# A change to a kernel

A Trainium2 kernel in Tile. Each change is traced through the code before it is run; then its result is given, and at the end why.

## The inputs

From the reference program:

~~~python
D_MODEL = 1024
BATCH = 1
SEQ = 1024
DEPTH = 1
CHUNK = 64
EPS = 1e-6
ATTN_HEAD_DIM = 64
ATTN_WIDTH = D_MODEL // 2
ATTN_HEADS = ATTN_WIDTH // ATTN_HEAD_DIM
LEFT_CHUNKS = 8
BAND = (LEFT_CHUNKS + 1) * CHUNK
REL_CLIP = 128
N_REL = 2 * REL_CLIP + 1
DN_HEAD_DIM = 128
DN_WIDTH = D_MODEL - ATTN_WIDTH
DN_HEADS = DN_WIDTH // DN_HEAD_DIM
CONV_WIDTH = 4
MIX_WIDTH = ATTN_WIDTH + DN_WIDTH
IN_PROJ_WIDTH = 3 * ATTN_WIDTH + 4 * DN_WIDTH + 2 * DN_HEADS
PEER_HEADS = 8
PEER_KEY_DIM = 256
PEER_HALF = PEER_KEY_DIM // 2
N_KEYS = 128
N_EXPERTS = N_KEYS * N_KEYS
PEER_TOPK = 16
PEER_BLOCK = 128
kernel_name = "hymba_chunkattn_gdn_peer_adaln"
~~~

The reference program's inputs, by name, type and shape:

~~~text
x: float32 [1, 1024, 1024]
c: float32 [1, 1024]
w_ada: float32 [1, 1024, 6144]
b_ada: float32 [1, 6144]
norm1_gain: float32 [1, 1024]
w_in: float32 [1, 1024, 3592]
attn_q_gain: float32 [1, 64]
attn_k_gain: float32 [1, 64]
attn_rel_bias: float32 [1, 8, 257]
attn_out_gain: float32 [1, 512]
dn_conv_w: float32 [1, 4, 1536]
dn_a_log: float32 [1, 4]
dn_dt_bias: float32 [1, 4]
dn_out_gain: float32 [1, 128]
w_out: float32 [1, 1024, 1024]
norm2_gain: float32 [1, 1024]
peer_w_query: float32 [1, 1024, 2048]
peer_query_gain: float32 [1, 256]
peer_sub_keys_1: float32 [1, 128, 128]
peer_sub_keys_2: float32 [1, 128, 128]
peer_expert_down: float32 [1, 16384, 1024]
peer_expert_up: float32 [1, 16384, 1024]
~~~

## The kernel

This version passes the check below.

~~~python
from contextlib import ExitStack
import numpy as np
import concourse.bass as bass
import concourse.tile as tile
from concourse import mybir
from concourse._compat import with_exitstack
import concourse._compat as _compat
def _quiet(msg, *args, **kwargs):
    pass
_compat.warn_once_per_call_stack = _quiet
try:
    bass.log.warn_once_per_call_stack = _quiet
except Exception:
    pass
F = mybir.dt.float32
BF = mybir.dt.float16
R = mybir.dt.float32r
I32 = mybir.dt.int32
U32 = mybir.dt.uint32
AF = mybir.ActivationFunctionType
OP = mybir.AluOpType
AX = mybir.AxisListType
PSUM = bass.MemoryType.PSUM
P = 128
D = 1024
S = 1024
NT = S // P
KD = D // P
AH, AD = 8, 64
DH, DD = 4, 128
PH, TOPK, NK = 8, 16, 128
NSLOT = PH * TOPK
EPS = 1e-6
BIG = 1e30
DENSE = (2, 3, 4, 5)
FRONT = {0: [('d', 0), ('u', 0)], 1: [('d', 1)]}
LATE = [('u', 1, 1), ('d', 6), ('u', 6, 1), ('d', 7), ('u', 7)]
SPARSE = tuple(t for t in range(NT) if t not in DENSE)
CT = len(DENSE)
T = CT * P
SCN = 4
NROW = 3
NMORE = 4
RINGS = {'P': 4, 'D': 12, 'M': 4, 'O': 3, 'R': 2, 'G': 6}
XBUFS = {'P': 1, 'O': 2}
WBUFS = {'P': 4, 'O': 3}
STEP = 10000
PRI = {'P': -2000, 'D': -15000, 'M': -16000, 'O': -5000, 'R': 0, 'G': 5000, 'A': 60000, 'U': 59000, 'C': 2000000}
SPREAD = {('P', 0): 'PR', ('D', 0): 'DDO'}
LAYOUT = 'acc more upp rawp wd dn hc gp'
DBUFS = dict(acc=1, more=NMORE, wd=SCN + 1, upp=SCN, hc=1, gp=3, dn=2, rawp=3)
FIRST = {'P': 1000, 'D': 1000, 'M': 1000, 'O': 1000, 'R': 1000, 'G': 1000}
NEARP = 3000
ADAP = 5000
SHIFT = {}
SLOPE = {}
BANKS = dict(P=2, D=2, M=1, O=2, R=1)
GQ = 8
GROUPS = [[0], [1, 2], [3, 4], [5, 6], [7]]
STARTS = [0, 16, 24] + [32 + 4 * k for k in range(5)] + [52 + k for k in range(8)]
LEVELS = (1, 2, 4, 8, 16, 32, 64)
def constants():
    i = np.arange(P)
    m, n = i[:, None], i[None, :]
    parts = [m == n, m <= n, m > n, np.where(n >= m, 0.0, -BIG)]
    for s in LEVELS:
        parts.append((m // (2 * s) == n // (2 * s)) & ((m // s) % 2 == 0) & ((n // s) % 2 == 1))
    parts.append(np.broadcast_to(np.arange(TOPK), (P, TOPK)))
    parts.append(np.broadcast_to(np.asarray(STARTS), (P, TOPK)))
    parts.append(np.ones((P, 1)))
    parts.append(np.broadcast_to(np.arange(P), (P, P)))
    return np.concatenate([np.asarray(x, np.float32) for x in parts], axis=1)
def lay_out(inp):
    g = {k: np.asarray(v) for k, v in inp.items()}
    o = {}
    o["x"] = g["x"][0]
    o["c"] = g["c"].reshape(KD, P).T
    o["w_ada"] = g["w_ada"][0].reshape(4, 2, P, 3, 4, 2, 256).transpose(3, 5, 0, 2, 1, 4, 6)
    o["b_ada"] = g["b_ada"][0].reshape(3, 4, 512).transpose(1, 0, 2)
    o["norm1_gain"] = g["norm1_gain"][0].reshape(KD, P).T
    w = g["w_in"][0]
    o["w_in"] = w[:, :3584].reshape(KD, P, 14, 256).transpose(2, 1, 0, 3)
    o["w_ab"] = w[:, 3584:].reshape(KD, P, 8).transpose(1, 0, 2)
    o["qk_gain"] = np.stack([np.tile(g["attn_q_gain"][0], 2), np.tile(g["attn_k_gain"][0], 2)], axis=1)
    rb = g["attn_rel_bias"][0]
    at = np.clip(np.arange(P)[:, None] + 128 - np.arange(256)[None, :], -128, 128) + 128
    o["attn_rel_bias"] = rb[:, at].transpose(1, 0, 2)
    o["far_bias"] = np.broadcast_to(rb[:, 256], (P, AH))
    o["mix_gain"] = np.concatenate([g["attn_out_gain"][0].reshape(4, P).T,
                                    np.broadcast_to(g["dn_out_gain"][0][:, None], (P, 4))], axis=1)
    o["dn_conv_w"] = g["dn_conv_w"][0].reshape(4, 12, P).transpose(2, 1, 0)
    o["dn_a_log"] = np.broadcast_to(g["dn_a_log"][0], (P, DH))
    o["dn_dt_bias"] = np.broadcast_to(g["dn_dt_bias"][0], (P, DH))
    o["w_out"] = g["w_out"][0].reshape(KD, P, 4, 256).transpose(2, 1, 0, 3)
    o["norm2_gain"] = g["norm2_gain"][0].reshape(KD, P).T
    o["peer_w_query"] = g["peer_w_query"][0].reshape(KD, P, 8, 256).transpose(2, 1, 0, 3)
    o["peer_query_gain"] = g["peer_query_gain"][0].reshape(2, P).T
    o["peer_sub_keys"] = np.stack([g["peer_sub_keys_1"][0].T, g["peer_sub_keys_2"][0].T], axis=1)
    o["peer_expert_down"] = g["peer_expert_down"][0]
    o["peer_expert_down_t"] = g["peer_expert_down"][0].reshape(NK, NK, KD, P).transpose(0, 3, 2, 1)
    o["peer_expert_up"] = g["peer_expert_up"][0]
    o["shape_consts"] = constants()
    return {k: np.ascontiguousarray(v) for k, v in o.items()}
@with_exitstack
def hybrid_layer(ctx, tc, a, out):
    nc = tc.nc
    V, A_, PE, G, SP = nc.vector, nc.scalar, nc.tensor, nc.gpsimd, nc.sync
    cpool = ctx.enter_context(tc.tile_pool(name="cpool", bufs=1))
    rows = ctx.enter_context(tc.tile_pool(name="rows", bufs=NROW))
    apool = ctx.enter_context(tc.tile_pool(name="apool", bufs=2))
    keep = ctx.enter_context(tc.tile_pool(name="keep", bufs=3))
    fx = ctx.enter_context(ExitStack())
    pools_ = {}
    for n in "ROKMDP":
        pools_[n] = fx.enter_context(tc.tile_pool(name="lane" + n, bufs=1))
    fpool = pools_["K"]
    pools_["G"] = pools_["R"]
    banks = {n: fx.enter_context(tc.tile_pool(name="banks" + n, bufs=BANKS[n], space=PSUM)) for n in "ROMDP"}
    banks["G"] = banks["R"]
    cur = ["P"]
    spread, turn = [""], [0]
    where = {}
    def lane(name, base, f, *args, tile_=None):
        keep_ = cur[0], tc.cur_priority
        cur[0], tc.cur_priority = name, where.get((name, base), base)
        spread[0] = SPREAD.get((name, tile_), "")
        r = f(*args)
        where[name, base] = tc.cur_priority
        cur[0], tc.cur_priority = keep_
        spread[0] = ""
        return r
    def mm():
        tags = spread[0] or cur[0]
        turn[0] += 1
        return banks[tags[turn[0] % len(tags)]].tile([P, 512], F, name="mm", tag="mm")
    def lt(shape, dt, name, bufs, tag=None):
        return pools_[cur[0][0]].tile(list(shape), dt, name=name, tag=(tag or name) + cur[0], bufs=bufs)
    def rg(shape=(P, 512), dt=F):
        return lt(shape, dt, "rg", RINGS[cur[0]])
    def x4(name, shape=(P, D), dt=F):
        return lt(shape, dt, name, XBUFS[cur[0]], "x")
    def sm(n):
        return lt([P, n], F, f"s{n}", 4)
    def wtile(name):
        return lt([P, 4, 256], F, name, WBUFS[cur[0]], "w")
    rows_ = lambda t: slice(t * P, (t + 1) * P)
    def const(name, shape, pool=fpool, src=None):
        t = pool.tile(list(shape), F, name=name)
        SP.dma_start(t, a[name] if src is None else src)
        return t
    cT = const("c", [P, KD])
    g1T = const("norm1_gain", [P, KD])
    g2T = const("norm2_gain", [P, KD], pools_["O"])
    NL = len(LEVELS)
    kr = pools_["R"].tile([P, 2 * TOPK + 1 + P], F, name="kr")
    SP.dma_start(kr, a["shape_consts"][:, (4 + NL) * P:])
    ones_col = kr[:, 2 * TOPK:2 * TOPK + 1]
    ident = cpool.tile([P, P], F, name="ident")
    SP.dma_start(ident, a["shape_consts"][:, 0:P])
    sc = fpool.tile([P, KD], F, name="sc")
    A_.activation(sc, cT, AF.Silu)
    def load_w(name, n):
        ws = []
        for hf in range(2):
            w = wtile("w")
            SP.dma_start(w, a[name][n][:, 4 * hf:4 * hf + 4])
            ws += [w[:, k, :] for k in range(4)]
        return ws
    last = []
    def ada_bank(b):
        ps = mm()
        modr, bada = rg(), rg()
        for g in range(4):
            SP.dma_start(bada[32 * g:32 * g + 1], a["b_ada"][g:g + 1, b])
        for c in range(2):
            for kk in range(4):
                for k2 in range(2):
                    w = wtile("w")
                    last[:] = [SP.dma_start(w, a["w_ada"][b, c, kk][:, k2]).ins]
                    k = 2 * kk + k2
                    for q in range(4):
                        PE.matmul(ps[32 * q:32 * q + 1, c * 256:c * 256 + 256], sc[:, k:k + 1], w[:, q, :],
                                  start=(k == 0), stop=(k == KD - 1), skip_group_check=True)
        for q in range(4):
            r = slice(32 * q, 32 * q + 1)
            V.tensor_tensor(modr[r, :], ps[r, :], bada[r, :], OP.add)
        return modr
    def cols(dst, q0, modr, gain=None):
        for n in range(2):
            ps = mm()
            r = slice(32 * (q0 + n), 32 * (q0 + n) + 1)
            for j in range(4):
                PE.matmul(ps[:, j:j + 1], modr[r, j * P:(j + 1) * P], ones_col[r, :], start=True, stop=True,
                          skip_group_check=True)
            h = slice(4 * n, 4 * n + 4)
            if gain is None:
                V.tensor_copy(dst[:, h], ps[:, 0:4])
            else:
                V.scalar_tensor_tensor(dst[:, h], ps[:, 0:4], 1.0, gain[:, h], op0=OP.add, op1=OP.mult)
    sh1, a1 = (fpool.tile([P, KD], F, name=n) for n in ("sh1", "a1"))
    sh2, a2 = (pools_["O"].tile([P, KD], F, name=n) for n in ("sh2", "a2"))
    gated = tc.dram_tile([2, D], F, name="gated")
    modr = ada_bank(0)
    first_loads = last[0]
    cols(sh1, 0, modr)
    cols(a1, 2, modr, g1T)
    def store_row(dst, q0, modr):
        for n in range(2):
            r = slice(32 * (q0 + n), 32 * (q0 + n) + 1)
            SP.dma_start(gated[dst:dst + 1, n * 512:(n + 1) * 512], modr[r, :])
    def gate_row(dst, which, cs=slice(0, D)):
        SP.dma_start(dst, gated[which:which + 1, cs].to_broadcast([P, cs.stop - cs.start]))
        return dst
    def ada_rest():
        modr = ada_bank(1)
        store_row(0, 0, modr)
        cols(sh2, 2, modr)
        yield
        modr = ada_bank(2)
        cols(a2, 0, modr, g2T)
        store_row(1, 2, modr)
        yield
    kc = fpool.tile([P, 3 * P], F, name="kc")
    SP.dma_start(kc, a["shape_consts"][:, P:4 * P])
    upto_m, after_m, causal = (kc[:, n * P:(n + 1) * P] for n in range(3))
    level = []
    for n in range(NL):
        raw = pools_["M"].tile([P, P], F, name="lraw", tag="lraw", bufs=1)
        SP.dma_start(raw, a["shape_consts"][:, (4 + n) * P:(5 + n) * P])
        level.append(fpool.tile([P, P], BF, name=f"level{n}"))
        V.tensor_copy(level[n], raw)
    tab16 = pools_["R"].tile([P, 2, TOPK], BF, name="tab16")
    iota_n = pools_["R"].tile([P, P], BF, name="iota_n")
    V.tensor_copy(iota_n, kr[:, 2 * TOPK + 1:])
    V.tensor_copy(tab16, kr[:, 0:2 * TOPK].rearrange("p (a b) -> p a b", a=2))
    ones_sq = fpool.tile([P, P], F, name="ones_sq")
    V.memset(ones_sq, 1.0)
    wab = const("w_ab", [P, KD, 8])
    qkg = const("qk_gain", [P, 2])
    V.tensor_scalar(qkg[:, 0:1], qkg[:, 0:1], AD ** -0.5, None, op0=OP.mult)
    neard = tc.dram_tile([P, AH, 256], F, name="neard")
    farb = const("far_bias", [P, AH])
    mixg = const("mix_gain", [P, KD])
    convw = const("dn_conv_w", [P, 12, 4])
    alog = const("dn_a_log", [P, DH])
    dtb = const("dn_dt_bias", [P, DH])
    qgain = const("peer_query_gain", [P, 2], pools_["O"])
    skT = const("peer_sub_keys", [P, 2, NK], pools_["O"])
    def near_bias():
        for p in range(4):
            near = rg((P, 2, 256))
            SP.dma_start(near, a["attn_rel_bias"][:, 2 * p:2 * p + 2])
            for h in range(2):
                V.tensor_scalar(near[:, h, :], near[:, h, :], farb[:, 2 * p + h:2 * p + h + 1], None, op0=OP.subtract)
            V.memset(near[0:64, :, 192:256], -BIG)
            SP.dma_start(neard[:, 2 * p:2 * p + 2], near)
            yield
    farm = fpool.tile([P, 384], F, name="farm")
    V.memset(farm, 0.0)
    V.memset(farm[64:128, 0:64], -BIG)
    na = fpool.tile([P, DH], F, name="na")
    A_.activation(na, alog, AF.Exp)
    V.tensor_scalar(na, na, -1.0, None, op0=OP.mult)
    def rsqrt(ss, n, scale):
        m, t = sm(n), sm(n)
        y = sm(n)
        V.tensor_scalar(m, ss, scale, EPS, op0=OP.mult, op1=OP.add)
        V.tensor_scalar(y.bitcast(I32), m.bitcast(I32), 1, None, op0=OP.logical_shift_right)
        V.tensor_scalar(y.bitcast(I32), y.bitcast(I32), -1.0, 1597463007.0, op0=OP.mult, op1=OP.add)
        for _ in range(3):
            V.scalar_tensor_tensor(t, y, -0.5, y, op0=OP.mult, op1=OP.mult)
            V.tensor_tensor(t, t, m, OP.mult)
            V.scalar_tensor_tensor(y, t, 1.5, y, op0=OP.add, op1=OP.mult)
        return y
    def b3(ap, n):
        return ap[:, :, None].to_broadcast([P, ap.shape[1], n])
    def v3(t, h):
        return t.rearrange("p (h d) -> p h d", h=h)
    def transpose4(src):
        ps = mm()
        for n in range(4):
            PE.transpose(ps[:, n * P:(n + 1) * P], src[:, n * P:(n + 1) * P], ident)
        return ps
    Sst = [fpool.tile([P, 512], F, name=f"state{n}") for n in range(2)]
    V.memset(Sst[0], 0.0)
    hist = fpool.tile([P, 12, 3], F, name="hist")
    V.memset(hist, 0.0)
    bgall = fpool.tile([P, NT, 8], F, name="bgall")
    ROUTE = {}
    x1d = tc.dram_tile([S, D], F, name="x1d")
    h2d = tc.dram_tile([S, D], F, name="h2d")
    h2Td = tc.dram_tile([CT, P, KD, P], F, name="h2Td")
    gd = tc.dram_tile([CT * 8, 2, P, 64, 16], F, name="gd")
    rec = tc.dram_tile([7, NT, P, 512], F, name="rec")
    QB, KB, VB, ZB, QA, KA, VA = range(7)
    def natural(hT, tiles, name, blk):
        ps = {t: mm() for t in tiles}
        for hf in range(2):
            w = load_w(name, 2 * blk + hf)
            for tt, t in enumerate(tiles):
                for k in range(KD):
                    PE.matmul(ps[t][:, hf * 256:hf * 256 + 256], hT[:, k, tt * P:(tt + 1) * P], w[k],
                              start=(k == 0), stop=(k == KD - 1), skip_group_check=True)
        return ps
    def transposed(hT, W, name, blk, n):
        per = 512 // W
        w = ps = None
        for c in range(n):
            if c % 2 == 0:
                w = load_w(name, (blk * n + c) // 2)
            if c % per == 0:
                ps = mm()
            for k in range(KD):
                PE.matmul(ps[:, (c % per) * W:(c % per + 1) * W], w[k][:, (c % 2) * P:(c % 2 + 1) * P], hT[:, k, :W],
                          start=(k == 0), stop=(k == KD - 1), skip_group_check=True)
            if c % per == per - 1:
                yield c - per + 1, per, ps
    def sumsq_heads(ps, h, ss=None):
        sq = rg()
        A_.activation(sq, ps, AF.Square)
        ss = sm(h) if ss is None else ss
        V.tensor_reduce(ss, v3(sq, h), AX.X, OP.add)
        return ss
    def norm_T(x, hT, tt, gain, shift):
        ss = sm(1)
        ss2 = sm(2)
        for q in range(2):
            junk = rg()
            A_.activation(junk, x[:, q * 512:(q + 1) * 512], AF.Square, accum_out=ss2[:, q:q + 1])
        V.tensor_tensor(ss, ss2[:, 0:1], ss2[:, 1:2], OP.add)
        r = rsqrt(ss, 1, 1.0 / D)
        xn = x
        A_.activation(xn, x, AF.Copy, scale=r)
        for q in range(2):
            ps = transpose4(xn[:, q * 512:(q + 1) * 512])
            for j in range(4):
                k = 4 * q + j
                A_.activation(hT[:, k, tt * P:(tt + 1) * P], ps[:, j * P:(j + 1) * P], AF.Identity,
                              bias=shift[:, k:k + 1], scale=gain[:, k:k + 1])
    def project(tiles):
        n = len(tiles)
        W = n * P
        hT = lt([P, KD, 256], F, "hT", 1)
        for tt, t in enumerate(tiles):
            x = x4("x")
            SP.dma_start(x, a["x"][rows_(t)])
            norm_T(x, hT, tt, a1, sh1)
            yield
        for tt, t in enumerate(tiles):
            ps = mm()
            for k in range(KD):
                PE.matmul(ps[:, 0:8], hT[:, k, tt * P:(tt + 1) * P], wab[:, k, :], start=(k == 0),
                          stop=(k == KD - 1))
            bg = bgall[:, t, :]
            e = sm(8)
            t8 = sm(8)
            v4 = sm(4)
            V.tensor_copy(bg[:, 0:4], ps[:, 0:4])
            V.tensor_tensor(bg[:, 4:8], ps[:, 4:8], dtb, OP.add)
            V.scalar_tensor_tensor(t8, bg, -1.0, bg, op0=OP.mult, op1=OP.min)
            A_.activation(e, t8, AF.Exp)
            V.tensor_scalar(v4, bg[:, 0:4], 0.0, None, op0=OP.min)
            A_.activation(v4, v4, AF.Exp)
            V.tensor_scalar(t8[:, 0:4], e[:, 0:4], 1.0, None, op0=OP.add)
            V.tensor_scalar(t8[:, 4:8], e[:, 4:8], 2.0, None, op0=OP.add)
            V.reciprocal(t8, t8)
            V.tensor_tensor(bg[:, 0:4], v4, t8[:, 0:4], OP.mult)
            z, z2, acc = sm(4), sm(4), sm(4)
            V.tensor_tensor(z, e[:, 4:8], t8[:, 4:8], OP.mult)
            V.tensor_tensor(z2, z, z, OP.mult)
            V.tensor_scalar(acc, z2, 1.0 / 17, None, op0=OP.mult)
            for m in (15, 13, 11, 9, 7, 5, 3):
                V.scalar_tensor_tensor(acc, acc, 1.0 / m, z2, op0=OP.add, op1=OP.mult)
            V.scalar_tensor_tensor(acc, acc, 1.0, z, op0=OP.add, op1=OP.mult)
            V.tensor_scalar(v4, bg[:, 4:8], 0.0, None, op0=OP.max)
            V.scalar_tensor_tensor(acc, acc, 2.0, v4, op0=OP.mult, op1=OP.add)
            V.tensor_tensor(bg[:, 4:8], acc, na, OP.mult)
            yield
        for blk in range(3):
            cvs = []
            for c0, per, ps in transposed(hT, W, "w_in", 3 + blk, 4):
                raw = lt([P, 524], F, "raw", 2)
                raw = raw[:, :per * (W + 3)].rearrange("p (a b) -> p a b", a=per)
                ch = slice(blk * 4 + c0, blk * 4 + c0 + per)
                V.tensor_copy(raw[:, :, 0:3], hist[:, ch, :])
                A_.activation(raw[:, :, 3:3 + W], v3(ps, per), AF.Copy)
                V.tensor_copy(hist[:, ch, :], raw[:, :, W:W + 3])
                for cc in range(per):
                    ch = blk * 4 + c0 + cc
                    cv = lt([P, 256], F, "cv", 4)
                    A_.activation(cv[:, :W], raw[:, cc, 0:W], AF.Copy, scale=convw[:, ch, 0:1])
                    for j in range(1, 4):
                        V.scalar_tensor_tensor(cv[:, :W], raw[:, cc, j:j + W], convw[:, ch, j:j + 1], cv[:, :W],
                                               op0=OP.mult, op1=OP.add)
                    A_.activation(cv[:, :W], cv[:, :W], AF.Silu)
                    cvs.append(cv)
                yield
            os_, ss = [], sm(4 * n)
            for tt, t in enumerate(tiles):
                ps = mm()
                for cc in range(4):
                    PE.transpose(ps[:, cc * P:(cc + 1) * P], cvs[cc][:, tt * P:(tt + 1) * P], ident)
                o = rg()
                if blk < 2:
                    A_.activation(o, ps, AF.Copy)
                    sumsq_heads(o, DH, ss[:, 4 * tt:4 * tt + 4])
                    os_.append(o)
                else:
                    V.tensor_tensor(v3(o, DH), v3(ps, DH), b3(bgall[:, t, 0:4], DD), OP.mult)
                    SP.dma_start(rec[VB, t], o)
                yield
            if blk < 2:
                r = rsqrt(ss, 4 * n, 1.0)
                if blk == 0:
                    V.tensor_scalar(r, r, DD ** -0.5, None, op0=OP.mult)
                for tt, t in enumerate(tiles):
                    o = os_[tt]
                    V.tensor_tensor(v3(o, DH), v3(o, DH), b3(r[:, 4 * tt:4 * tt + 4], DD), OP.mult)
                    SP.dma_start(rec[(QB, KB)[blk], t], o)
                yield
        for blk in range(3):
            ps_ = natural(hT, tiles, "w_in", blk)
            if blk < 2:
                qs_, ss = [], sm(8 * n)
                for tt, t in enumerate(tiles):
                    qs_.append(rg())
                    A_.activation(qs_[tt], ps_[t], AF.Copy)
                    sumsq_heads(qs_[tt], AH, ss[:, 8 * tt:8 * tt + 8])
                r = rsqrt(ss, 8 * n, 1.0 / AD)
                yield
            ps_ = [ps_.pop(t) for t in tiles] if blk == 2 else None
            for tt, t in enumerate(tiles):
                if blk == 2:
                    d = rg()
                    A_.activation(d, ps_[tt], AF.Copy)
                else:
                    qn = qs_[tt]
                    V.tensor_tensor(v3(qn, AH), v3(qn, AH), b3(r[:, 8 * tt:8 * tt + 8], AD), OP.mult)
                    pt = transpose4(qn)
                    d = qn
                    A_.activation(d, pt, AF.Copy, scale=qkg[:, blk:blk + 1])
                SP.dma_start(rec[(QA, KA, VA)[blk], t], d)
                yield
        ps_ = natural(hT, tiles, "w_in", 6)
        for tt, t in enumerate(tiles):
            zs = rg()
            A_.activation(zs, ps_[t], AF.Silu)
            SP.dma_start(rec[ZB, t], zs)
            yield
    def attention(t, mixT):
        m0 = max(0, 4 - t)
        nk = 5 - m0
        oa = rg()
        for p in range(4):
            cs = slice(p * P, (p + 1) * P)
            kv = lt([P, 11, P], F, "kv", 1)
            SP.dma_start(kv[:, 0, :], rec[QA, t][:, cs])
            for n, kind in ((1, KA), (6, VA)):
                SP.dma_start(kv[:, n + m0:n + 5, :],
                             rec[kind, t - 4 + m0:t + 1, :, cs].rearrange("m p c -> p m c"))
            near = lt([P, 2, 256], F, "near", 1)
            SP.dma_start(near, neard[:, 2 * p:2 * p + 2])
            ss_, rs = [], sm(2)
            for hh in range(2):
                hp = slice(hh * 64, hh * 64 + 64)
                s = lt([P, 640], F, "sx", 2)
                init = BIG
                for lo, hi, bias in ((m0, 3, farm[:, min(m0, 2) * P:]), (max(m0, 3), 5, near[:, hh, (max(m0, 3) - 3) * P:])):
                    if lo >= hi:
                        continue
                    ps = mm()
                    PE.matmul(ps[:, :(hi - lo) * P], kv[hp, 0, :],
                              kv[hp, 1 + lo:1 + hi, :].rearrange("p m c -> p (m c)"), start=True, stop=True,
                              skip_group_check=True)
                    mf = sm(1)
                    V.tensor_tensor_reduce(s[:, lo * P:hi * P], ps[:, :(hi - lo) * P], bias, -1.0, init, OP.add,
                                           OP.min, accum_out=mf)
                    init = mf
                A_.activation(s[:, m0 * P:], s[:, m0 * P:], AF.Exp, bias=mf, scale=-1.0, accum_out=rs[:, hh:hh + 1])
                ss_.append(s)
            yield
            blocks = [(hh, m) for hh in range(2) for m in range(m0, 5)]
            PT = {}
            for b0 in range(0, len(blocks), 4):
                part = blocks[b0:b0 + 4]
                pt = mm()
                for n, (hh, m) in enumerate(part):
                    PE.transpose(pt[:, n * P:(n + 1) * P], ss_[hh][:, m * P:(m + 1) * P], ident)
                d = rg()
                A_.activation(d[:, :len(part) * P], pt[:, :len(part) * P], AF.Copy)
                for n, bm in enumerate(part):
                    PT[bm] = d[:, n * P:(n + 1) * P]
            po = mm()
            for hh in range(2):
                for m in range(m0, 5):
                    PE.matmul(po[:, hh * 64:hh * 64 + 64], PT[hh, m], kv[:, 6 + m, hh * 64:hh * 64 + 64],
                              start=(m == m0), stop=(m == 4), skip_group_check=True)
            V.reciprocal(rs, rs)
            V.tensor_tensor(v3(oa[:, cs], 2), v3(po[:, 0:P], 2), b3(rs, AD), OP.mult)
            yield
        junk = rg()
        ss = sm(1)
        A_.activation(junk, oa, AF.Square, accum_out=ss)
        r = rsqrt(ss, 1, 1.0 / 512)
        A_.activation(oa, oa, AF.Copy, scale=r)
        ps = transpose4(oa)
        for j in range(4):
            A_.activation(mixT[:, j, :], ps[:, j * P:(j + 1) * P], AF.Copy, scale=mixg[:, j:j + 1])
        yield
    def heads(f):
        ps = mm()
        for h in range(DH):
            f(ps[:, h * P:(h + 1) * P], slice(h * P, (h + 1) * P))
        return ps
    def copy(ps, scale=1.0):
        d = rg()
        A_.activation(d, ps, AF.Copy, scale=scale)
        return d
    def mul(eng, d, s, w):
        eng.tensor_tensor(v3(d, DH), v3(s, DH), w, OP.mult)
    def tri(ap):
        return ap[:, None, :].to_broadcast([P, DH, P])
    def delta(t, mixT):
        bg = bgall[:, t, :]
        beta, g = bg[:, 0:4], bg[:, 4:8]
        S0, S1 = Sst[t % 2], Sst[(t + 1) % 2]
        qn, kn, vb = rg(), rg(), rg()
        for d, kind in ((kn, KB), (qn, QB), (vb, VB)):
            SP.dma_start(d, rec[kind, t])
        ug = rg()
        V.tensor_tensor(v3(ug, DH), tri(upto_m), b3(g, P), OP.mult)
        ps = mm()
        for n, lhs in enumerate((upto_m, after_m, ones_sq)):
            PE.matmul(ps[:, 4 * n:4 * n + 4], lhs, g, start=True, stop=True, skip_group_check=True)
        e3 = lt([P, 12], F, "e3", 2)
        A_.activation(e3, ps[:, 0:12], AF.Exp)
        ps = mm()
        PE.matmul(ps, after_m, ug, start=True, stop=True)
        dec = ug
        V.tensor_tensor(v3(dec, DH), v3(ps, DH), tri(causal), OP.add)
        A_.activation(dec, dec, AF.Exp)
        kb = rg()
        mul(V, kb, kn, b3(beta, DD))
        kT = copy(transpose4(kn))
        kbT = copy(transpose4(kb))
        yield
        LT = rg()
        ps = heads(lambda o, h: PE.matmul(o, kT[:, h], kbT[:, h], start=True, stop=True, skip_group_check=True))
        V.tensor_tensor(LT, ps, dec, OP.mult)
        U = rg()
        V.tensor_tensor(v3(U, DH), v3(LT, DH), tri(level[0]), OP.mult)
        V.scalar_tensor_tensor(v3(U, DH), v3(U, DH), -1.0, tri(ident), op0=OP.mult, op1=OP.add)
        T_ = copy(transpose4(U))
        yield
        AT = rg()
        side = iter(delta_side(kb, qn, kn, e3, kT, AT, dec))
        for n in range(1, NL):
            C = rg()
            V.tensor_tensor(v3(C, DH), v3(LT, DH), tri(level[n]), OP.mult)
            Xm = copy(heads(lambda o, h: PE.matmul(o, C[:, h], T_[:, h], start=True, stop=True,
                                                   skip_group_check=True)))
            next(side, None)
            if n < NL - 1:
                p2 = heads(lambda o, h: PE.matmul(o, U[:, h], Xm[:, h], start=True, stop=True,
                                                  skip_group_check=True))
                V.tensor_tensor(T_, T_, p2, OP.subtract)
            p3 = heads(lambda o, h: PE.matmul(o, Xm[:, h], U[:, h], start=True, stop=True, skip_group_check=True))
            V.tensor_tensor(U, U, p3, OP.subtract)
            yield
        qgT = QG.pop()
        wT = copy(heads(lambda o, h: PE.matmul(o, kb[:, h], U[:, h], start=True, stop=True,
                                               skip_group_check=True)), scale=-1.0)
        def f(o, h):
            PE.matmul(o, U[:, h], vb[:, h], start=True, stop=False, skip_group_check=True)
            PE.matmul(o, wT[:, h], S0[:, h], start=False, stop=True, skip_group_check=True)
        vn = copy(heads(f))
        yield
        zs = rg()
        SP.dma_start(zs, rec[ZB, t])
        pk = heads(lambda o, h: PE.matmul(o, kn[:, h], vn[:, h], start=True, stop=True, skip_group_check=True))
        for h in range(DH):
            hs = slice(h * P, (h + 1) * P)
            V.scalar_tensor_tensor(S1[:, hs], S0[:, hs], e3[:, 8 + h:9 + h], pk[:, hs], op0=OP.mult, op1=OP.add)
        def f(o, h):
            PE.matmul(o, qgT[:, h], S0[:, h], start=True, stop=False, skip_group_check=True)
            PE.matmul(o, AT[:, h], vn[:, h], start=False, stop=True, skip_group_check=True)
        ps = heads(f)
        ob = copy(ps)
        ss = sumsq_heads(ob, DH)
        r = rsqrt(ss, DH, 1.0 / DD)
        V.tensor_tensor(v3(ob, DH), v3(ob, DH), b3(r, DD), OP.mult)
        V.tensor_tensor(ob, ob, zs, OP.mult)
        yield
        ps = transpose4(ob)
        A_.activation(mixT[:, 4:8, :], v3(ps, 4), AF.Copy, scale=mixg[:, 4:5])
        yield
    QG = []
    def scale4(d, w):
        for h in range(DH):
            hs = slice(h * P, (h + 1) * P)
            A_.activation(d[:, hs], d[:, hs], AF.Copy, scale=w[:, h:h + 1])
    def delta_side(kb, qn, kn, e3, kT, AT, dec):
        qT = copy(transpose4(qn))
        ps = heads(lambda o, h: PE.matmul(o, kT[:, h], qT[:, h], start=True, stop=True, skip_group_check=True))
        V.tensor_tensor(AT, ps, dec, OP.mult)
        yield
        scale4(qn, e3[:, 0:4])
        yield
        QG.append(copy(transpose4(qn)))
        yield
        scale4(kb, e3[:, 0:4])
        yield
        scale4(kn, e3[:, 4:8])
        yield
    def output(tiles, mixT):
        W = len(tiles) * P
        xs = []
        for t in tiles:
            xs.append(x4("x1"))
            SP.dma_start(xs[-1], a["x"][rows_(t)])
        for nb in range(2):
            ps_ = natural(mixT, tiles, "w_out", nb)
            cs = slice(nb * 512, (nb + 1) * 512)
            g1 = rg()
            gate_row(g1, 0, cs)
            for t, x in zip(tiles, xs):
                tmp = rg()
                V.tensor_tensor(tmp, ps_[t], g1, OP.mult)
                V.tensor_tensor(x[:, cs], x[:, cs], tmp, OP.add)
            yield
        h2T = lt([P, KD, 256], F, "h2T", 1)
        for tt, (t, x) in enumerate(zip(tiles, xs)):
            SP.dma_start(x1d[rows_(t)], x)
            norm_T(x, h2T, tt, a2, sh2)
            yield
            own = h2T[:, :, tt * P:(tt + 1) * P]
            if t in DENSE:
                SP.dma_start(h2Td[DENSE.index(t)], own)
            else:
                h2 = x4("h2")
                for q in range(2):
                    ps = mm()
                    for j in range(4):
                        PE.transpose(ps[:, j * P:(j + 1) * P], own[:, 4 * q + j, :], ident)
                    A_.activation(h2[:, q * 512:(q + 1) * 512], ps, AF.Copy)
                SP.dma_start(h2d[rows_(t)], h2)
            yield
            TOP[t] = (lt([P, 16, TOPK], F, "v12", 2), lt([P, 16, TOPK], U32, "i12", 2), lt([P, PH], F, "ssq", 2))
        for blk in range(4):
            for c0, per, ps in transposed(h2T, W, "peer_w_query", blk, 4):
                q, sq = rg(), rg()
                A_.activation(sq, ps, AF.Square)
                for c in range(2):
                    A_.activation(q.rearrange("p (a c w) -> p a c w", c=2, w=W)[:, :, c, :],
                                  ps.rearrange("p (a c w) -> p a c w", c=2, w=W)[:, :, c, :], AF.Copy,
                                  scale=qgain[:, c:c + 1])
                yield
                pairs = [(blk * 2 + c0 // 2 + a_, tt) for a_ in range(per // 2) for tt in range(len(tiles))]
                def part(src, n, c):
                    a_, tt = divmod(n, len(tiles))
                    at = (2 * a_ + c) * W + tt * P
                    return src[:, at:at + P]
                pq = mm()
                for n in range(2):
                    for c in range(2):
                        PE.matmul(pq[:, n:n + 1], part(sq, n, c), ones_col, start=(c == 0), stop=(c == 1),
                                  skip_group_check=True)
                for n, (hd, tt) in enumerate(pairs):
                    V.tensor_copy(TOP[tiles[tt]][2][:, hd:hd + 1], pq[:, n:n + 1])
                ps = mm()
                for n in range(2):
                    for c in range(2):
                        PE.matmul(ps[:, (2 * n + c) * P:(2 * n + c + 1) * P], part(q, n, c), skT[:, c, :], start=True,
                                  stop=True, skip_group_check=True)
                sc_ = copy(ps)
                for n, (hd, tt) in enumerate(pairs):
                    for c in range(2):
                        m = 2 * n + c
                        top16(sc_[:, m * P:(m + 1) * P], P, TOP[tiles[tt]][0][:, 2 * hd + c, :],
                              TOP[tiles[tt]][1][:, 2 * hd + c, :])
                    yield
    def top16(src, width, vals, idx):
        wk = lt([P, P], F, "wk", 2)
        V.max(vals[:, 0:8], src)
        V.max_index(idx[:, 0:8], vals[:, 0:8], src)
        V.match_replace(wk[:, :width], vals[:, 0:8], src, -3e38)
        V.max(vals[:, 8:16], wk[:, :width])
        V.max_index(idx[:, 8:16], vals[:, 8:16], wk[:, :width])
    TOP = {}
    def choose(t):
        v12, i12, ssq = TOP.pop(t)
        NC_ = 60
        v1 = v12.rearrange("p (h c) k -> p h c k", c=2)[:, :, 0, :]
        v2 = v12.rearrange("p (h c) k -> p h c k", c=2)[:, :, 1, :]
        cand = rg((P, 512))[:, :PH * NC_].rearrange("p (h n) -> p h n", h=PH)
        for c0, a0, na_, nb in ((0, 0, 1, 16), (16, 1, 2, 8), (32, 3, 5, 4), (52, 8, 8, 1)):
            V.tensor_tensor(cand[:, :, c0:c0 + na_ * nb].rearrange("p h (a b) -> p h a b", b=nb),
                            v1[:, :, a0:a0 + na_, None].to_broadcast([P, PH, na_, nb]),
                            v2[:, :, None, 0:nb].to_broadcast([P, PH, na_, nb]), OP.add)
        tv = lt([P, PH, TOPK], F, "tv", 1)
        pos = lt([P, PH, TOPK], U32, "pos", 1)
        yield
        for h in range(PH):
            top16(cand[:, h, :], NC_, tv[:, h, :], pos[:, h, :])
            if h % 2:
                yield
        i16 = lt([P, 16, TOPK], BF, "i16", 1)
        V.tensor_copy(i16, i12)
        i16 = i16.rearrange("p (h c) k -> p h c k", c=2)
        d1 = lt([P, PH, TOPK], BF, "d1", 1)
        V.tensor_copy(d1[:, :, 0:1], i16[:, :, 0, 0:1])
        V.tensor_tensor(d1[:, :, 1:], i16[:, :, 0, 1:], i16[:, :, 0, 0:TOPK - 1], OP.subtract)
        pf, pb, m7, m3, b_ = (lt([P, PH, TOPK], BF, n, 1) for n in ("pf", "pb", "m7", "m3", "b_"))
        pw = lt([P, PH, TOPK], U32, "pw", 1)
        V.tensor_copy(pf, pos)
        V.tensor_scalar(pw, pos, 7, None, op0=OP.bitwise_and)
        V.tensor_copy(m7, pw)
        V.tensor_scalar(pw, pos, 3, None, op0=OP.bitwise_and)
        V.tensor_copy(m3, pw)
        V.scalar_tensor_tensor(b_, pf, 16.0, pf, op0=OP.is_lt, op1=OP.mult)
        V.scalar_tensor_tensor(pb, pf, 16.0, m7, op0=OP.is_ge, op1=OP.mult)
        V.tensor_tensor(b_, b_, pb, OP.add)
        V.tensor_tensor(m7, m3, m7, OP.subtract)
        V.scalar_tensor_tensor(pb, pf, 32.0, m7, op0=OP.is_ge, op1=OP.mult)
        V.tensor_tensor(b_, b_, pb, OP.add)
        V.scalar_tensor_tensor(pb, pf, 52.0, m3, op0=OP.is_ge, op1=OP.mult)
        V.tensor_tensor(b_, b_, pb, OP.subtract)
        yield
        e12 = lt([P, 2, PH, TOPK], F, "e12", 1)
        full = [P, PH, TOPK, TOPK]
        for half in range(2):
            for h4 in (slice(0, 4), slice(4, 8)):
                oh = rg((P, 1024), BF).rearrange("p (h s k) -> p h s k", h=4, s=TOPK)
                src, tb, op = (pf, tab16[:, 1], OP.is_ge) if half == 0 else (b_, tab16[:, 0], OP.is_equal)
                V.tensor_tensor(oh.rearrange("p h s k -> p (h s) k"),
                                src[:, h4].rearrange("p h s -> p (h s)")[:, :, None].to_broadcast([P, 64, TOPK]),
                                tb[:, None, :].to_broadcast([P, 64, TOPK]), op)
                for h in range(4):
                    w = d1[:, h4.start + h] if half == 0 else i16[:, h4.start + h, 1]
                    V.tensor_tensor(oh[:, h], oh[:, h], w[:, None, :].to_broadcast([P, TOPK, TOPK]), OP.mult)
                o3 = oh.rearrange("p h s k -> p (h s) k")
                V.tensor_tensor(o3[:, :, 0:8], o3[:, :, 0:8], o3[:, :, 8:16], OP.add)
                V.tensor_tensor(o3[:, :, 0:4], o3[:, :, 0:4], o3[:, :, 4:8], OP.add)
                V.tensor_tensor(o3[:, :, 0:2], o3[:, :, 0:2], o3[:, :, 2:4], OP.add)
                V.tensor_tensor(e12[:, half, h4].rearrange("p h s -> p (h s)")[:, :, None], o3[:, :, 0:1],
                                o3[:, :, 1:2], OP.add)
            yield
        r = rsqrt(ssq, PH, 1.0 / 256)
        if t in SPARSE:
            gt = keep.tile([P, PH, TOPK], F, name="gt", tag="gt")
        else:
            gt = lt([P, PH, TOPK], F, "gd", 2)
        V.tensor_tensor(gt, tv, tv[:, :, 0:1].to_broadcast([P, PH, TOPK]), OP.subtract)
        V.tensor_tensor(gt, gt, b3(r, TOPK), OP.mult)
        A_.activation(gt, gt, AF.Exp)
        gs = sm(8)
        V.tensor_reduce(gs, gt, AX.X, OP.add)
        V.reciprocal(gs, gs)
        V.tensor_tensor(gt, gt, b3(gs, TOPK), OP.mult)
        if t in DENSE:
            GATE[t] = e12, gt
            return
        idf = lt([P, PH, TOPK], F, "idf", 1)
        V.scalar_tensor_tensor(idf, e12[:, 0], 128.0, e12[:, 1], op0=OP.mult, op1=OP.add)
        idx = keep.tile([P, NSLOT], I32, name="idx", tag="idx")
        V.tensor_copy(idx, idf.rearrange("p h s -> p (h s)"))
        ROUTE[t] = (idx, gt.rearrange("p h s -> p (h s)"))
        yield
    GATE = {}
    def gates_dense(t):
        e12, gt = GATE.pop(t)
        ps = mm()
        for n, src in enumerate((e12[:, 0], e12[:, 1], gt)):
            PE.transpose(ps[:, n * P:(n + 1) * P], src.rearrange("p h s -> p (h s)"), ident)
        keys = lt([P, 2, P], BF, "gkeys", 1)
        V.tensor_copy(keys, ps[:, 0:2 * P].rearrange("p (a b) -> p a b", a=2))
        parts = lt([P, 2, P], F, "gparts", 1)
        V.tensor_scalar(parts[:, 0, :], ps[:, 2 * P:3 * P], 16384.0, None, op0=OP.mult)
        ghalf = lt([P, P], BF, "ghalf", 1)
        V.tensor_copy(ghalf, parts[:, 0, :])
        V.tensor_tensor(parts[:, 1, :], parts[:, 0, :], ghalf, OP.subtract)
        for blk in range(8):
            stg = lt([P, P, 16], F, "stg", 1)
            for q in range(2):
                n0 = blk * 16 + q * GQ
                oh1, oh2, whi, wlo = (rg((P, GQ * P), BF).rearrange("p (n i) -> p n i", n=GQ) for _ in range(4))
                for oh, key in ((oh1, 0), (oh2, 1)):
                    V.tensor_tensor(oh, iota_n[:, None, :].to_broadcast([P, GQ, P]),
                                    keys[:, key, n0:n0 + GQ, None].to_broadcast([P, GQ, P]), OP.is_equal)
                for h in range(GQ // 4):
                    ps = mm()
                    for j in range(4):
                        n = 4 * h + j
                        for m, w in enumerate((whi, wlo)):
                            A_.activation(w[:, n, :], oh2[:, n, :], AF.Copy, scale=parts[:, m, n0 + n:n0 + n + 1])
                            PE.matmul(ps[:, j * P:(j + 1) * P], w[:, n, :], oh1[:, n, :], start=(m == 0),
                                      stop=(m == 1), skip_group_check=True)
                    c0 = GQ * q + 4 * h
                    A_.activation(stg[:, :, c0:c0 + 4], ps.rearrange("p (n i) -> p i n", i=P), AF.Copy,
                                  scale=2.0 ** -14)
                yield
            for hf in range(2):
                SP.dma_start(gd[DENSE.index(t) * 8 + blk, hf], stg[:, hf * 64:hf * 64 + 64, :])
    pools = [rows] * NROW
    def row_tile(name):
        pools.append(pools.pop(0))
        return pools[-1].tile([P, D], F, name=name, tag="row")
    def down(t):
        idx, gt = ROUTE[t]
        h2 = apool.tile([P, D], F, name="h2a", tag="xa", bufs=1)
        SP.dma_start(h2, h2d[rows_(t)])
        act = apool.tile([P, NSLOT], F, name="act", tag="act", bufs=2)
        for j in range(NSLOT):
            r = row_tile("row")
            G.indirect_dma_start(out=r, out_offset=None, in_=a["peer_expert_down"],
                                 in_offset=bass.IndirectOffsetOnAxis(ap=idx[:, j:j + 1], axis=0))
            V.tensor_tensor_reduce(r, r, h2, 1.0, 0.0, OP.mult, OP.add, accum_out=act[:, j:j + 1])
            yield
        A_.activation(act, act, AF.Gelu)
        V.tensor_tensor(act, act, gt, OP.mult)
        ROUTE[t] = (idx, act)
        yield
    def up(t):
        idx, w = ROUTE.pop(t)
        y = apool.tile([P, D], F, name="y", tag="ya", bufs=1)
        for j in range(NSLOT):
            row = row_tile("row")
            G.indirect_dma_start(out=row, out_offset=None, in_=a["peer_expert_up"],
                                 in_offset=bass.IndirectOffsetOnAxis(ap=idx[:, j:j + 1], axis=0))
            if j == 0:
                V.tensor_scalar(y, row, w[:, 0:1], None, op0=OP.mult)
            else:
                V.scalar_tensor_tensor(y, row, w[:, j:j + 1], y, op0=OP.mult, op1=OP.add)
            yield
        x1 = row_tile("x1a")
        SP.dma_start(x1, x1d[rows_(t)])
        g2 = gate_row(row_tile("g2a"), 1)
        for c in range(2):
            cs = slice(c * 512, (c + 1) * 512)
            V.tensor_tensor(g2[:, cs], y[:, cs], g2[:, cs], OP.mult)
            V.tensor_tensor(x1[:, cs], x1[:, cs], g2[:, cs], OP.add)
        SP.dma_start(out[rows_(t)], x1)
        yield
    def dense():
        cx = ExitStack()
        dp = {}
        for n in LAYOUT.split():
            if n.startswith("pad"):
                V.memset(cx.enter_context(tc.tile_pool(name="pad", bufs=1)).tile([P, int(n[3:])], F, name="pad")[:, 0:1], 0.0)
                continue
            dp[n] = cx.enter_context(tc.tile_pool(name=n, bufs=DBUFS[n]))
        acc, wd, upp, hc, gp, dn, rawp = (dp[n] for n in ("acc", "wd", "upp", "hc", "gp", "dn", "rawp"))
        pools.extend([dp["more"]] * NMORE)
        pyc = cx.enter_context(tc.tile_pool(name="pyc", bufs=4, space=PSUM))
        pat = cx.enter_context(tc.tile_pool(name="pat", bufs=2, space=PSUM))
        yield
        hhi = hc.tile([P, KD, T], R, name="hhi")
        hlo = hc.tile([P, KD, T], R, name="hlo")
        for n in range(CT):
            ts_ = slice(n * P, (n + 1) * P)
            raw = rawp.tile([P, KD, P], F, name="hraw", tag="raw")
            SP.dma_start(raw, h2Td[n])
            A_.activation(hhi[:, :, ts_], raw, AF.Copy)
            V.tensor_tensor(hlo[:, :, ts_], raw, hhi[:, :, ts_].bitcast(F), OP.subtract)
        yacc = acc.tile([P, CT, D], F, name="yacc")
        def split(pool, tag, src, shape):
            x = rawp.tile(shape, F, name="raw" + tag, tag="raw")
            SP.dma_start(x, src)
            hi = pool.tile(shape, R, name=tag + "hi", tag=tag + "hi")
            lo = pool.tile(shape, R, name=tag + "lo", tag=tag + "lo")
            A_.activation(hi, x, AF.Copy)
            V.tensor_tensor(lo, x, hi.bitcast(F), OP.subtract)
            return hi, lo
        for s in range(NK // SCN):
            if s % 2 == 0:
                hf, i0 = divmod(s * SCN, 64)
                gt = []
                for q in range(2):
                    gt.append(gp.tile([P, CT * 4, 2 * SCN, 16], F, name="g", tag="g"))
                    SP.dma_start(gt[q], gd[q * CT * 4:(q + 1) * CT * 4, hf, :, i0:i0 + 2 * SCN, :].rearrange("b p i n -> p b i n"))
            W, U = [], []
            for c in range(SCN):
                e = s * SCN + c
                dhi, dlo = split(dn, "d", a["peer_expert_down_t"][e], [P, KD, P])
                ps = pat.tile([P, T], F, name="at", tag="at")
                n = 0
                for l, r in ((dhi, hhi), (dhi, hlo), (dlo, hhi)):
                    for k in range(KD):
                        PE.matmul(ps, l[:, k, :], r[:, k, :], start=(n == 0), stop=(n == 3 * KD - 1))
                        n += 1
                g = wd.tile([P, T], F, name="gl", tag="gl", bufs=2)
                A_.activation(g, ps, AF.Gelu)
                for q in range(2):
                    gq = g[:, q * T // 2:(q + 1) * T // 2].rearrange("p (b n) -> p b n", n=16)
                    V.tensor_tensor(gq, gq, gt[q][:, :, (s % 2) * SCN + c, :], OP.mult)
                whi = wd.tile([P, T], R, name="whi", tag="whi")
                wlo = wd.tile([P, T], R, name="wlo", tag="wlo")
                A_.activation(whi, g, AF.Copy)
                V.tensor_tensor(wlo, g, whi.bitcast(F), OP.subtract)
                W.append((whi, wlo))
                U.append(split(upp, "u", a["peer_expert_up"][e * P:(e + 1) * P, :], [P, D]))
                yield
            for n in range(CT):
                ts_ = slice(n * P, (n + 1) * P)
                for hf in range(2):
                    cs = slice(hf * 512, (hf + 1) * 512)
                    ps = pyc.tile([P, 512], F, name="yc", tag="yc")
                    m = 0
                    for (whi, wlo), (uhi, ulo) in zip(W, U):
                        for l, r in ((whi, uhi), (whi, ulo), (wlo, uhi)):
                            PE.matmul(ps, l[:, ts_], r[:, cs], start=(m == 0), stop=(m == 3 * SCN - 1))
                            m += 1
                    if s == 0:
                        A_.activation(yacc[:, n, cs], ps, AF.Copy)
                    else:
                        V.tensor_tensor(yacc[:, n, cs], yacc[:, n, cs], ps, OP.add)
                yield
        g2 = gate_row(row_tile("g2c"), 1)
        for n in range(CT):
            t = DENSE[n]
            x1 = row_tile("x1c")
            SP.dma_start(x1, x1d[rows_(t)])
            V.tensor_tensor(yacc[:, n, :], yacc[:, n, :], g2, OP.mult)
            V.tensor_tensor(x1, x1, yacc[:, n, :], OP.add)
            SP.dma_start(out[rows_(t)], x1)
        cx.close()
    def run(gen):
        for _ in gen:
            pass
    def experts(seq):
        live = []
        for kind, t, *more in seq:
            if kind == "d":
                live.append(["A", t * STEP + PRI["A"], next, down(t)])
            else:
                live.append(["A", t * STEP + PRI["U"] + 500, next, up(t)])
            if more:
                continue
            while live:
                for item in list(live):
                    if lane(*item, live) is live:
                        live.remove(item)
    def when(name, t):
        return max(FIRST.get(name, 1000), t * SLOPE.get(name, STEP) + PRI[name] + SHIFT.get((name, t), 0))
    tc.cur_priority = 0
    for n, g in enumerate(GROUPS):
        lane("P", when("P", g[0]), run, project(g), tile_=g[0])
        if n == 0:
            with tc.issue_after(first_loads):
                lane("M", NEARP, run, near_bias())
            lane("P", ADAP, run, ada_rest())
        mixT = pools_["O"].tile([P, KD, 256], F, name="mixT", tag="mixT", bufs=1)
        for tt, t in enumerate(g):
            own = mixT[:, :, tt * P:(tt + 1) * P]
            lane("D", when("D", t), run, delta(t, own), tile_=t)
            lane("M", when("M", t), run, attention(t, own), tile_=t)
        with tc.issue_after(first_loads) if n == 0 else ExitStack():
            lane("O", when("O", g[0]), run, output(g, mixT), tile_=g[0])
        for t in g:
            lane("R", when("R", t), run, choose(t), tile_=t)
            if t in DENSE:
                lane("G", when("G", t), run, gates_dense(t), tile_=t)
            experts(FRONT.get(t, ()))
    fx.close()
    d_ = dense()
    lane("C", PRI["C"], next, d_)
    experts(LATE)
    lane("C", PRI["C"], run, d_)
def kernel(**inputs):
    import concourse.bacc as _bacc
    from concourse.bass_utils import run_bass_kernel_spmd as _run
    arrays = {f"in_{k}_dram": v for k, v in lay_out(inputs).items()}
    nc = _bacc.Bacc("TRN2", target_bir_lowering=False, num_devices=1)
    a = {k[3:-5]: nc.dram_tensor(k, v.shape, mybir.dt.from_np(v.dtype), kind="ExternalInput").ap()
         for k, v in arrays.items()}
    out = nc.dram_tensor("out_0_dram", (S, D), F, kind="ExternalOutput").ap()
    with tile.TileContext(nc, schedule_with_timeline_sim=True) as tc:
        hybrid_layer(tc, a, out)
    r = _run(nc, [arrays], core_ids=[0])
    return np.asarray(r.results[0]["out_0_dram"]).reshape(1, S, D)
~~~

## The check

Each version is built for the chip and then run in the instruction-level simulator with its race detector on. The run must end, and the outputs must be finite and agree with the reference within bounds. A version can fail by a data race, a semaphore race, a deadlock, NaN or inf, wrong values, a read of memory that it has not written, or a refusal by the build. The simulator fills memory that was never written with NaN and refuses most reads of bytes that still belong to an earlier tile. Tile gives a tile its slot at its first write; tiles of one tag take their slots in the order in which the code first writes them, while other ready work may be reordered; a deadlock over slots is found when the kernel is built. The race detector takes semaphore waits and drains, with what follows from them, as order. Queue order serves between TensorE's matmuls and transposes, except in the row-tile case below; on another engine it does not order a compute instruction's write after an earlier compute instruction's read, whatever the distance. It also counts as data races, when nothing orders them, two engines on one PSUM bank and 32-partition quadrant, reads included; two matmuls from different row tiles of one tiling mode into one bank and quadrant; and two Pool instructions in which different Q7 cores both read or both write the same 16 partitions, the cores being counted from each operand's start partition. A wait on an engine's compute instruction covers its earlier compute instructions. Most reads of SBUF or PSUM bytes last written under another tensor's name are refused, padding included.

## Change 1, to the kernel above

~~~diff
--- before.py
+++ after.py
@@ -56,6 +56,7 @@
 SLOPE = {}
 BANKS = dict(P=2, D=2, M=1, O=2, R=1)
 GQ = 8
+BANKW = {"M": 384}
 GROUPS = [[0], [1, 2], [3, 4], [5, 6], [7]]
 STARTS = [0, 16, 24] + [32 + 4 * k for k in range(5)] + [52 + k for k in range(8)]
 LEVELS = (1, 2, 4, 8, 16, 32, 64)
@@ -132,7 +133,8 @@
     def mm():
         tags = spread[0] or cur[0]
         turn[0] += 1
-        return banks[tags[turn[0] % len(tags)]].tile([P, 512], F, name="mm", tag="mm")
+        tag = tags[turn[0] % len(tags)]
+        return banks[tag].tile([P, BANKW.get(tag, 512)], F, name="mm", tag="mm")
     def lt(shape, dt, name, bufs, tag=None):
         return pools_[cur[0][0]].tile(list(shape), dt, name=name, tag=(tag or name) + cur[0], bufs=bufs)
     def rg(shape=(P, 512), dt=F):
@@ -481,8 +483,8 @@
             yield
             blocks = [(hh, m) for hh in range(2) for m in range(m0, 5)]
             PT = {}
-            for b0 in range(0, len(blocks), 4):
-                part = blocks[b0:b0 + 4]
+            for b0 in range(0, len(blocks), 3):
+                part = blocks[b0:b0 + 3]
                 pt = mm()
                 for n, (hh, m) in enumerate(part):
                     PE.transpose(pt[:, n * P:(n + 1) * P], ss_[hh][:, m * P:(m + 1) * P], ident)
@@ -503,9 +505,12 @@
         A_.activation(junk, oa, AF.Square, accum_out=ss)
         r = rsqrt(ss, 1, 1.0 / 512)
         A_.activation(oa, oa, AF.Copy, scale=r)
-        ps = transpose4(oa)
-        for j in range(4):
-            A_.activation(mixT[:, j, :], ps[:, j * P:(j + 1) * P], AF.Copy, scale=mixg[:, j:j + 1])
+        for js in ((0, 1, 2), (3,)):
+            ps = mm()
+            for n, j in enumerate(js):
+                PE.transpose(ps[:, n * P:(n + 1) * P], oa[:, j * P:(j + 1) * P], ident)
+            for n, j in enumerate(js):
+                A_.activation(mixT[:, j, :], ps[:, n * P:(n + 1) * P], AF.Copy, scale=mixg[:, j:j + 1])
         yield
     def heads(f):
         ps = mm()
~~~

### Trace

1. The diff, hunk by hunk.
- Hunk 1 adds `BANKW = {"M": 384}`, a width per PSUM pool letter.
- Hunk 2 makes `mm()` allocate `[P, BANKW.get(tag, 512)]`. Tiles of pool `banksM` (bufs 1, tag "mm") become 384 fp32 columns; pools P, D, O, R, G keep 512.
- Hunk 3 groups the probability transposes in `attention` by 3 instead of 4. It touches `pt` (banksM), `d = rg()` (tag "rgM", 4 slots) and `PT`.
- Hunk 4 replaces `transpose4(oa)` by two `mm()` tiles, for `js` (0,1,2) and (3,). It touches banksM, `oa`, `mixT[:, j, :]` and `mixg`.

2. Who draws from banksM? `tags = spread[0] or cur[0]`, and `SPREAD = {('P', 0): 'PR', ('D', 0): 'DDO'}` holds no M. Only lane M does: `near_bias` and `attention`. `near_bias` calls no `mm()`. In `attention`, `transpose4` was the only helper with a 512-column need, and hunk 4 removes it. `rsqrt` uses `sm` only. No other lane receives a narrow tile.

3. Does every M use fit 384 columns? Score matmuls write `ps[:, :(hi - lo) * P]`. For t ≥ 4, m0 = 0: the first range is lo 0, hi 3, giving 384 columns, and the second is lo 3, hi 5, giving 256. For t = 0, m0 = 4: the first is skipped by `lo >= hi`, the second is 128. `pt` takes at most 3·128 = 384. `po` uses 128. The tail uses 384, then 128. A row is 1536 bytes, padded to one bank, and the Trainium skill, "PSUM — Partial Sum Buffer", gives a bank 2 KiB per partition with one matmul output inside one bank. The bank total remains 2+2+1+2+1 = 8. All accesses lie inside the tile and none reads padding.

4. Hunk 4 on its single bank. The first tile gets three transposes at columns 0, 128, 256, and three ScalarE copies read exactly those. The second tile waits for their release, gets one transpose of `oa[:, 384:512]` at columns 0:128, and one copy to `mixT[:, 3, :]` with `mixg[:, 3:4]`. The readers need only `mixT`, as before, so the second tile waits on work that can finish. Values for j = 0..3 are unchanged, and a ScalarE read of fp32 PSUM is legal.

5. Hunk 3, number of groups. `len(blocks) = 2·(5 − m0)`.
- t = 0: 2 blocks, 1 group before, 1 after.
- t = 1: 4 blocks, 1 before, 2 after.
- t = 2: 6 blocks, 2 before, 2 after.
- t = 3: 8 blocks, 2 before, 3 after.
- t = 4..7: 10 blocks, 3 before, 4 after (b0 = 0, 3, 6, 9).
Indexing holds: `PT[bm] = d[:, n * P:(n + 1) * P]` lies inside `d[:, :len(part) * P]`, which the copy writes. Each group takes one `d = rg()`.

6. How many "rgM" tiles must be live together? `rg` calls `lt(shape, dt, "rg", RINGS[cur[0]])`, with `RINGS['M'] = 4`. The tiles of this tag in `attention` are `oa`, each `d`, and `junk`. `oa = rg()` has no slot until its first write, `V.tensor_tensor(v3(oa[:, cs], 2), v3(po[:, 0:P], 2), ...)` at the end of p = 0. It stays live through p = 1, 2, 3 and until the tail transposes read it. In the passing code the peak at t ≥ 4 is `oa` plus 3 `d`, which is 4 and equals the ring size. After the change it is `oa` plus 4 `d`, which is 5.

7. Can an early `d` be released before the last `d` needs a slot? The readers of every `d` are the matmuls `PE.matmul(po[:, hh * 64:hh * 64 + 64], PT[hh, m], ...)`. They write `po = mm()`, a banksM tile, and `BANKS` has M=1. The `pt` tiles precede `po` in the tag's write order. So `po` gets the bank only once the last `pt` is released, which needs its reader `A_.activation(d[:, :len(part) * P], pt[...], AF.Copy)`, which needs a slot for the last `d`. No `d` of one p is released before all of them are written.

8. Run t = 4, p = 0. `oa` is still unwritten. Slots from t = 3 come free as its tail completes, which depends on nothing in t = 4. d0, d1, d2, d3 take the four slots. `po` gets the bank after pt3 is released. The matmuls for hh = 0, m = 0..4 and hh = 1, m = 0..4 read d0 (blocks 0–2), d1 (3–5), d2 (6–8), d3 (9) and release them. The write to `oa[:, 0:128]` then finds a slot. This trip closes, with `oa` holding one slot from here on.

9. Run t = 4, p = 1. Three slots remain. pt0 to d0, pt1 to d1, pt2 to d2 fill them. pt3 takes the bank and receives the transpose of block (1, 4). Its copy into d3 asks for a fifth slot. The holders are:
- `oa`, released only after the tail, which follows p = 1..3;
- d0, d1, d2, released only after the `po` matmuls.
`po` waits for the bank held by pt3, pt3 waits for its copy, the copy waits for a slot, and the slots wait for `po`. The cycle rests on tag order and slot counts alone, so no reordering of other ready work opens it.

10. Do earlier tiles fail first? At t = 1 and t = 2 the peak is `oa` plus 2, which is 3. At t = 3 it is `oa` plus 3, which is 4 and fits exactly. At the tail, `junk` with `oa` needs 2. `near_bias` holds one `near` per trip, each released by its store to `neard`. Tiles 0..3 can be scheduled. The first blocked point is t = 4, p = 1, and t = 5, 6, 7 have the same shape.

11. Could the narrower tile yield a second M slot? The pool is opened with `bufs=BANKS[n]`, which is 1 for M, and the diff leaves that line and `RINGS` untouched. Width changes the tile's size and not the slot count, so `po` and pt3 cannot be live together.

12. Weighing. Bounds, values and operand legality close in steps 2 to 5, and the tail rewrite closes in step 4. One fault remains, certain on every schedule: at t = 4, p = 1, four `d` tiles plus `oa` need five slots of a four-slot tag, while the one M bank keeps `po` from freeing any. A deadlock over slots is found when the kernel is built, before any simulation. The forecast is a deadlock reported at build.

Verdict before the run: it deadlocks (chance of passing: 3 in 100).

### Result

The version deadlocked.

~~~text
DeadlockException: Deadlock detected!
Tile x1_13556 (needed by I-13557, InstDMACopy from kernel.py::625) is waiting for a slot of tag 'xO' of pool 'laneO' (bufs=2); all of that tag's slots are held by x1_9299, x1_9301.
Tile w_9327 (needed by I-9328, InstDMACopy from kernel.py::168) is waiting for a slot of tag 'wO' of pool 'laneO' (bufs=3); all of that tag's slots are held by w_9305, w_9307, w_9325.
Tile kv_9146 (needed by I-9147, InstDMACopy from kernel.py::459) is waiting for a slot of tag 'kvM' of pool 'laneM' (bufs=1); all of that tag's slots are held by kv_9084.
Tile near_9212 (needed by I-9213, InstDMACopy from kernel.py::464) is waiting for a slot of tag 'nearM' of pool 'laneM' (bufs=1); all of that tag's slots are held by near_9150.
Tile mm_9133 (needed by I-9134, InstMatmult from kernel.py::498) is waiting for a slot of tag 'mm' (without tag= or offset=, a tile's tag is its name) of pool 'banksM' (bufs=1); all of that tag's slots are held by mm_9129.
Tile rg_9131 (needed by I-9132, InstActivation from kernel.py::492) is waiting for a slot of tag 'rgM' of pool 'laneM' (bufs=4); all of that tag's slots are held by rg_9021, rg_9115, rg_9121, rg_9127.
Tile mixT_12457 (needed by I-12728, InstActivation from kernel.py::600) is waiting for a slot of tag 'mixT' (without tag= or offset=, a tile's tag is its name) of pool 'laneO' (bufs=1); all of that tag's slots are held by mixT_8228.
Tile mm_15804 (needed by I-15805, InstMatmult from kernel.py::539) is waiting for a slot of tag 'mm' (without tag= or offset=, a tile's tag is its name) of pool 'banksD' (bufs=2); all of that tag's slots are held by mm_12723, mm_13272.
If the tiles on a line above must be live at the same time, raise bufs= for their tag or give some of them another tag.
  line 982, in kernel: with tile.TileContext(nc, schedule_with_timeline_sim=True) as tc:
~~~

## Trying a fix

Step 9 found this fault: `rg_9131` is the fourth `d`; `rg_9021` is `oa`, and `rg_9115`, `rg_9121`, `rg_9127` are the earlier three. `mm_9129` is pt3, and `mm_9133` is `po`. Repair: three `d` tiles of four blocks, filled through narrow `pt` tiles, needing no extra SBUF.

~~~diff
--- before.py
+++ after.py
@@ -484,11 +484,13 @@
             blocks = [(hh, m) for hh in range(2) for m in range(m0, 5)]
             PT = {}
-            for b0 in range(0, len(blocks), 3):
-                part = blocks[b0:b0 + 3]
-                pt = mm()
-                for n, (hh, m) in enumerate(part):
-                    PE.transpose(pt[:, n * P:(n + 1) * P], ss_[hh][:, m * P:(m + 1) * P], ident)
+            for b0 in range(0, len(blocks), 4):
+                part = blocks[b0:b0 + 4]
                 d = rg()
-                A_.activation(d[:, :len(part) * P], pt[:, :len(part) * P], AF.Copy)
+                for c0 in range(0, len(part), 3):
+                    sub = part[c0:c0 + 3]
+                    pt = mm()
+                    for n, (hh, m) in enumerate(sub):
+                        PE.transpose(pt[:, n * P:(n + 1) * P], ss_[hh][:, m * P:(m + 1) * P], ident)
+                    A_.activation(d[:, c0 * P:(c0 + len(sub)) * P], pt[:, :len(sub) * P], AF.Copy)
                 for n, bm in enumerate(part):
                     PT[bm] = d[:, n * P:(n + 1) * P]
~~~

Ten blocks now take three `d` tiles, so `oa` plus three fills exactly the four `rgM` slots, as in the passing kernel. The PSUM groups are 3, 1, 3, 1, 2, all within 384 columns, and each copy frees the single M bank without asking for a further slot once its `d` exists. Each block is copied to its own columns before being read. SBUF totals are unchanged. The remaining risk, that scheduling shifts elsewhere expose another slot cycle, looks small. Chance of passing: 93 in 100.

The patched version passed the check.

The run confirms that `oa` plus three `d` fit the four slots and that the narrow M tile passes the check; the patched version was not run on a chip. The patch cures the fault. It gives up one `d` per `pt`: at t ≥ 4 each p now takes five `pt` turns on the M bank. "three `d` tiles of four blocks" is false: the third holds two. Another place is `RINGS['M']` raised to 5, untested, at 2048 more bytes per partition.

## Why change 1 failed

The rule comes from the code, `RINGS['M'] = 4` and `BANKS` M=1: the tiles that one trip keeps live together must fit their tag's slots, since the readers that would free them need the one bank. Before the change, grouping by 4 protected these lines: ten blocks took three `d`, which with `oa` filled the ring exactly, with no slot to spare.

On a chip. The build stops while the instructions are being ordered, so no program exists and nothing reaches a chip.

The trace in hindsight. The forecast was right. Steps 6, 7 and 9 decided it, and they hold. The message does not name t or p, so the location t = 4, p = 1 rests on the counts of steps 5, 8 and 10. The 384-column M tile and the tail rewrite stand unchanged in the patched version, which passed; the `pt` tiles still take at most three blocks, but in groups of 3, 1, 3, 1, 2 at t ≥ 4.

To carry over. When a change makes groups smaller so that a loop allocates more tiles of one tag, count the tiles that must be live together, long-lived ones such as `oa` included, against that tag's slots at the largest trip. Check also whether their readers need a single-slot PSUM tag that the last group still holds.
